# A change to a kernel

A Trainium2 kernel in raw Bass. Each change is traced through the code before it is run; then its result is given, and at the end why.

## The inputs

From the reference program:

~~~python
D_MODEL = 1024
BATCH = 1
SEQ = 512
DEPTH = 2
N_HEADS = 16
HEAD_DIM = 64
A_HEADS = 8
B_HEADS = 8
MOBA_BLOCK = 256
MOBA_TOPK = 3
MOBA_Q_CHUNK = 64
IDX_HEADS = 16
IDX_DIM = 64
DSA_TOPK_MAX = 256
DSA_Q_CHUNK = 128
DILATED_PATTERNS = ((128, 1), (512, 4), (2048, 16))
REL_BUCKETS = 32
REL_MAX_DIST = 128
D_FF = 2816
CONV_WIDTH = 3
RMS_EPS = 1e-6
DEPTH_2 = 1
CTX_LEN = 256
GRID_W = 64
BRANCH_WIDTH = 512
N_BRANCH = 3
A_KV_HEADS = 2
WINDOW = 128
B_KV_HEADS = 2
C_HEADS = 4
C_DK = 128
C_DV = 128
CHUNK = 64
BLOCK = 128
CONV_W = 3
ROPE_THETA = 10000.0
AXIS_ROPE_DIM = HEAD_DIM // 2
N_MOD = 6
EPS = 1e-6
NEG_BIG = -1e30
PROJ_SIZES = (A_HEADS * HEAD_DIM, A_KV_HEADS * HEAD_DIM, A_KV_HEADS * HEAD_DIM,
              B_HEADS * HEAD_DIM, B_KV_HEADS * HEAD_DIM, B_KV_HEADS * HEAD_DIM,
              C_HEADS * C_DK, C_HEADS * C_DK, C_HEADS * C_DK, C_HEADS * C_DV, C_HEADS * C_DV,
              N_BRANCH * D_MODEL)
PROJ_WIDTH = sum(PROJ_SIZES)
def setup_inputs(seed=0):
    out = dict(first_inputs(seed))
    for name, value in second_inputs(seed + 1).items():
        if name != "x":
            out[name + "_2"] = value
    return out
def setup_inputs(seed=0):
    import zlib
    import numpy as np
    out = dict(_drawn_inputs(seed))
    spreads = {}
    factors = {'idx_k_norm': 4.696,
     'attn_norm': 2.96,
     'final_norm': 2.809,
     'ctx_2': 4.4,
     'b_mod_2': 2.826,
     'norm_mix_2': 7.284,
     'norm_ffn_2': 9.971,
     'sink_a_2': 8.0,
     'qn_b_2': 8.0,
     'kn_b_2': 8.0,
     'gn_c_2': 8.0,
     'b_dw_2': 23.633}
    for name, (base, spread) in spreads.items():
        noise = np.random.default_rng([zlib.crc32(name.encode()), seed]).standard_normal(out[name].shape)
        drawn = base * np.exp(spread * noise) if base else spread * noise
        out[name] = jnp.asarray(drawn.astype(out[name].dtype))
    for name, factor in factors.items():
        out[name] = (out[name] * factor).astype(out[name].dtype)
    return out
~~~

## The kernel

This version passes the check below. Parts that the changes do not touch are left out, as marked.

~~~python
import math
from contextlib import ExitStack
import numpy as np
import concourse.bass as bass
from concourse import mybir
F = mybir.dt.float32
R = mybir.dt.float32r
U8 = mybir.dt.uint8
ALU = mybir.AluOpType
ACT = mybir.ActivationFunctionType
AX = mybir.AxisListType
S = 512
# ... lines 13 to 83 left out
    def up(self, step, by=1):
        self.n += by
        self.value[step] = self.n
        return self.sem, by
    def at(self, step):
        return self.sem, 0 if self.counting else self.value[step]
# ... lines 90 to 97 left out
        self.do, self.seen = do, {}
    def wait_ge(self, sem, value):
        if self.seen.get(id(sem), 0) < value:
            self.do.wait_ge(sem, value)
            self.seen[id(sem)] = value
# ... lines 103 to 106 left out
def build_in(nc, t, out, ctx):
    signals = []
    def signal(name):
        signals.append(Signal(ctx.enter_context(nc.semaphore(name))))
        return signals[-1]
# ... lines 112 to 115 left out
    def sb(name, shape, dt=F, at=None):
        n = int(np.prod(shape[1:])) * (1 if dt == U8 else 4)
        n = (n + 63) // 64 * 64
        if at is None:
            off = top[0]
            top[0] += n
        else:
            off = at
        assert off + n <= nc.sbuf_usable_end, (name, off + n)
        return nc.alloc_sbuf_tensor_at(name, list(shape), dt, offset=off)
    psum = ctx.enter_context(nc.psum_tensor("psum", [128, 4096], F))
    ps = [psum[:, i * 1024:i * 1024 + 1024] for i in range(4)]
    bank = [psum[:, i * 512:i * 512 + 512] for i in range(8)]
# ... lines 129 to 132 left out
    def in_blocks(x):
        return x.rearrange("p (i n) -> p i n", n=128)
    def turned(x):
        return x.rearrange("p (i n) -> p i n", n=128)[:, :, ::-1]
# ... lines 137 to 156 left out
    den = sb("den", [128, 16, 4])
# ... lines 158 to 165 left out
    Pr = sb("Pr", [128, 2, 2, S])
    PT = sb("PT", [128, 2, 4, S])
    mix_at = top[0]
    mixH = sb("mixH", [128, 8, S], R)
    mixL = sb("mixL", [128, 8, S], R)
# ... lines 171 to 173 left out
    kiT = Sp[:, 1, :]
    wiR = sb("wiR", [128, 4, 16])
# ... lines 176 to 182 stand in the diff
    gL = sb("gL", [128, HALF, S], R)
    cv = [sb(f"cv{i}", [128, S]) for i in range(2)]
# ... lines 185 to 195 left out
    wHx, wLx = [[sb(f"w{x}x{i}", [128, D], R, at=mark1 + (HALF * S * 4, 0)[i == 2] + 6144 + 4096 * (2 * (i % 2) + (x == "L")))
                 for i in range(3)] for x in "HL"]
# ... lines 198 to 213 left out
    nothing = sb("nothing", [128, 1])
    top[0] = hc_at + 16384
    SP = sb("SP", [128, 2, 2, 769])
# ... lines 217 to 242 left out
    kd = [sb("kd0", [128, 640]), kd1]
# ... lines 244 to 272 left out
        both = x[:, a:a + 2 * step].rearrange("p (u m) -> p u m", u=2)[:, :, 0:S]
# ... lines 274 to 280 left out
        both = PS[:, b_ - 1:b_ - 1 + 2 * 769].rearrange("p (u m) -> p u m", u=2)[:, :, 0:S:2 * b_]
# ... lines 282 to 302 left out
    d_ctx, d_band, d_lm, d_out = (signal(f"d_{x}") for x in ("ctx", "band", "lm", "out"))
    d_rope, d_park, d_back = several("d_rope", 2), signal("d_park"), several("d_back", 4)
    w_hi, w_lo, gemm = signal("w_hi"), signal("w_lo"), signal("gemm")
    ev_a, ev_v = signal("ev_a"), signal("ev_v")
    eps_s, x_s, sq_s, ss_v, ss_p, tot = (signal(x) for x in ("eps_s", "x_s", "sq_s", "ss_v", "ss_p", "tot"))
# ... lines 308 to 315 stand in the diff
    at_s, at_bz, at_i, at_m, at_x, at_r, at_p, at_t, at_c, at_pv, at_fh, at_low = (
        signal("at_" + x) for x in ("s", "bz", "i", "m", "x", "r", "p", "t", "c", "pv", "fh", "low"))
    ah_p = signal("ah_p")
    up_s, rt_mm, rt_c = signal("up_s"), signal("rt_mm"), signal("rt_c")
    cv_a, cv_v, sg_a, sg_p, gh_s, gl_s = (signal(x) for x in ("cv_a", "cv_v", "sg_a", "sg_p", "gh_s", "gl_s"))
    sg2, sgv = signal("sg2"), signal("sgv")
# ... lines 322 to 334 left out
        signal(x) for x in ("y_h", "y_lv", "y_lp", "m_g", "m_v", "m_p", "m_h", "m_l", "g_silu", "fin_s", "fin_g"))
    units = weight_units()
    at = {u: n for n, u in enumerate(units)}
# ... lines 338 to 361 left out
    def ac_high(ac, n):
        if n < len(units):
            ac.wait_ge(*d_raw[n % NR].at(n))
            if n in apart:
                ac.wait_ge(*gemm.at(at["wout", 0]))
            elif n >= NH:
                ac.wait_ge(*gemm.at(unit_before(n)))
            ac.do.activation(flat_of(wHb, n), flat_of(rawb, n), ACT.Copy).then_inc(*w_hi.up(n))
# ... lines 370 to 374 left out
    def pe_steps(pe, n, parts, group):
        H, L, kt = tiles_of(wHb, n), tiles_of(wLb, n), size(n)[0]
        if n:
            pe.wait_ge(*low_at(n))
        for k in range(kt):
            if n == 0 and k in (0, 4):
                pe.wait_ge(*(low_at(0) if k else half_lo.at(0)))
            for high, low, o, ready in parts:
                ready(k)
                pe.do.matmul(o, H[:, k, :], high(k), start=k == 0, stop=False)
                pe.do.matmul(o, H[:, k, :], low(k), start=False, stop=False)
                ins = pe.do.matmul(o, L[:, k, :], high(k), start=False, stop=k == kt - 1)
            if k == kt - 1:
                ins.then_inc(*gemm.up(n))
            if k % group == group - 1:
                yield
    def pe_unit(pe, n, *parts):
        for _ in pe_steps(pe, n, parts, size(n)[0]):
# ... lines 393 to 399 left out
    def h_part(pe, z, o):
        high, low, ready = norm_ready(pe, z, (hH, hL))
        return high, low, o, ready
    late = slice(128, S)
# ... lines 404 to 422 left out
    def ac_scale(ac, z, n, to=rs):
# ... lines 424 to 445 left out
        ins = pe.do.matmul(bank[7][:, tokens(t)], C("ones"), ssum[:, tokens(t)], start=True, stop=k == 7)
# ... lines 447 to 543 left out
    def ac_begin(ac):
        ac.wait_ge(*d_raw[0].at(0))
        ac.do.activation(flat_of(wHb, 0)[:, 0:512], flat_of(rawb, 0)[:, 0:512], ACT.Copy).then_inc(*half_hi.up(0))
        ac.do.activation(flat_of(wHb, 0)[:, 512:1024], flat_of(rawb, 0)[:, 512:1024], ACT.Copy).then_inc(*w_hi.up(0))
# ... lines 548 to 571 left out
    def ve_first_low(ve, high, low, a):
        ve.wait_ge(*high.at(0))
        ve.do.tensor_tensor(flat_of(wLb, 0)[:, a:a + 512], flat_of(rawb, 0)[:, a:a + 512],
                            flat_of(wHb, 0)[:, a:a + 512].bitcast(F), ALU.subtract).then_inc(*low.up(0))
# ... lines 576 to 582 left out
        def __init__(self, layer, u, name, index, kind, c, half=0):
# ... lines 584 to 587 left out
    def layer_units(layer):
        names = [("we", 0, "ki", 0)] + [("we", 1 + c, "qi", c) for c in range(8)] if layer == 0 else []
        for p in range(8):
            for i, kind in enumerate("qkv"):
                names.append(("we", 9 + (p // 4) * 12 + 4 * i + p % 4, kind, p) if layer == 0 else
                             ("wq1", 8 * i + p, kind, p))
        names += [(f"wo{layer}", 8 * half + m, "wo", m, half) for half in range(2) for m in range(8)]
        return [Unit(layer, u, *x) for u, x in enumerate(names)]
    fill = [layer_units(layer) for layer in range(2)]
    def qkv(layer, kind, p):
        return next(x for x in fill[layer] if x.kind == kind and x.c == p)
# ... lines 599 to 605 stand in the diff
        if x.kind == "wo":
            return x_s.at(((x.name, x.half), x.c))
        return ev_a.at(x.n)
    def layer_order(a):
        if a.layer == 1:
            out_ = [("ticks", 24)]
# ... lines 612 to 629 stand in the diff
                    next(ticks)
            elif what == "half":
# ... lines 632 to 640 stand in the diff
        for rest in (ticks, steps):
            for _ in rest:
                raise AssertionError("a layer's order is short")
    def pe_fill(pe, layer):
        def turn(x):
            pe.wait_ge(*ev_a.at(x.n))
            for i in range(4):
                ins = pe.do.transpose(x.bank[:, i * 128:i * 128 + 128], hf[x.c % 2][:, i * 128:i * 128 + 128], ident)
            ins.then_inc(*vt_mm.up((layer, x.c)))
        def mixed(half):
            def ready(k):
                pe.wait_ge(*at_low.at((attn[layer].key, 4 * half + k)))
            return lambda k: mixH[:, 4 * half + k, :], lambda k: mixL[:, 4 * half + k, :], ready
        for x in fill[layer]:
            if x.u >= (2 if layer else 4):
                pe.wait_ge(*evicted(fill[layer][x.u - 2]))
            elif layer == 1:
                pe.wait_ge(*up_s.at((0, 21, "g")))
            if x.kind == "wo":
                high, low, ready = mixed(x.half)
                part = (high, low, x.bank, ready)
            else:
                part = late_part(pe, x.bank) if x.kind == "qi" else h_part(pe, f"attn{layer}", x.bank)
            before_ = fill[layer][x.u - 1] if x.u else x
# ... lines 665 to 675 stand in the diff
                if i == 2 and layer and x.u == 2:
                    pe_factor(pe, 1)
                yield
    def ac_fill(ac, layer):
        def turn(x):
            ac.wait_ge(*vt_mm.at((layer, x.c)))
            if x.c >= 3:
                ac.wait_ge(*at_pv.at((attn[layer].key, x.c - 3)))
            ac.wait_ge(*rt_c.at(layer))
            for b in range(4):
                ins = ac.do.activation(vR[:, x.c % 3, b, :], x.bank[:, b * 128:b * 128 + 128], ACT.Identity,
                                       scale=rsT[:, b, 0:1])
            ins.then_inc(*vt_c.up((layer, x.c)))
        for x in fill[layer]:
            before_ = fill[layer][x.u - 1] if x.u else x
            for i in range(x.ticks):
                if i == (1 if x.kind == "wo" else 3) and before_.kind == "v":
                    turn(before_)
# ... lines 694 to 702 stand in the diff
                    ac_index_key(ac)
            elif x.kind == "v":
                ac.wait_ge(*gemm.at(x.n))
                if x.c >= 2:
                    ac.wait_ge(*vt_mm.at((layer, x.c - 2)))
                elif x.c == 0 and layer == 0:
                    ac.wait_ge(*ev_v.at((at["we", 0], "w")))
                ac.do.activation(hf[x.c % 2][:], x.bank, ACT.Copy).then_inc(*ev_a.up(x.n))
            ac_high(ac, x.n + 3)
            if x.kind == "wo" and x.half == 1:
                z = f"ffn{layer}"
                ac.wait_ge(*x_s.at(((x.name, 1), x.c)))
                if x.c == 0:
                    ac_last_total(ac, z)
                    ac.wait_ge(*gemm.at(qkv(layer, "v", 7).n))
# ... lines 718 to 720 left out
    def ve_fill(ve, layer):
        for x in fill[layer]:
            for i in range(x.ticks):
                if i == x.ticks // 2 and x.u:
                    ve_low(ve, fill[layer][x.u - 1].n + 3)
# ... lines 726 to 734 stand in the diff
                    ve_factor(ve, 0)
                elif x.c == 4:
                    ve_index_key(ve)
            elif x.kind in ("q", "k"):
# ... lines 739 to 745 stand in the diff
                    ve.do.scalar_tensor_tensor(turned(qT[:, x.c % 3, :]), in_blocks(x.bank), -0.125, in_blocks(rs[:]),
                                               ALU.mult, ALU.mult).then_inc(*ev_v.up(x.n))
                else:
                    ve.do.tensor_tensor(kT[:, x.c % 3, :], x.bank, rs[:], ALU.mult).then_inc(*ev_v.up(x.n))
                if layer and x.kind == "k" and x.u == 1:
# ... lines 751 to 760 left out
    def sp_fill(sp, layer):
        for x in fill[layer]:
            for i in range(x.ticks):
                if i == x.ticks // 2 and x.u:
                    sp_raw(sp, fill[layer][x.u - 1].n + 6)
                if i < x.ticks - 1:
                    yield
            if x.u == len(fill[layer]) - 1:
# ... lines 769 to 777 stand in the diff
        pe.wait_ge(*ev_v.at((at["we", 0], "t")))
# ... lines 779 to 782 left out
        ins.then_inc(*ik_t.up(0))
    def ac_index_key(ac):
        ac.wait_ge(*ev_v.at((at["we", 0], "k2")))
        ac.wait_ge(*tot.at("attn0"))
        ac.do.activation(sq[0][:], kiT, ACT.Square).then_inc(*ik_sq.up(0))
        ac.wait_ge(*ik_mm.at(0))
# ... lines 789 to 794 stand in the diff
        ve.wait_ge(*rs_s.at("attn0"))
        ve.wait_ge(*gemm.at(k))
        ve.do.tensor_tensor(kiT[0:64, :], bank[0][0:64, :], rs[0:64, :], ALU.mult).then_inc(*ev_v.up((k, "k")))
        ve.do.tensor_tensor(kiT[64:128, :], bank[0][0:64, :], rs[0:64, :], ALU.mult).then_inc(*ev_v.up((k, "k2")))
        ve.do.scalar_tensor_tensor(hf[0][64:80, :], bank[0][64:80, :], 0.25, rs[64:80, :], ALU.mult,
                                   ALU.mult).then_inc(*ev_v.up((k, "w")))
        ve.wait_ge(*ev_v.at((k, "w")))
        ve.do.tensor_tensor(turned(wit[64:80, :]), in_blocks(hf[0][64:80, :]), in_blocks(rs[64:80, :]),
                            ALU.mult).then_inc(*ev_v.up((k, "t")))
    def ve_index_key(ve):
# ... lines 805 to 810 stand in the diff
    index_items += [(3, c) for c in range(8)]
# ... lines 812 to 817 left out
    def index_bank(n):
# ... lines 819 to 826 stand in the diff
            pe.wait_ge(*ik_w.at(0))
        elif n == 1:
            pe.wait_ge(*ik_ln.at(0))
            pe.wait_ge(*rt_c.at(0))
        else:
# ... lines 832 to 840 stand in the diff
        ac.wait_ge(*sc_mm.at(n))
        if n >= 2:
            ac.wait_ge(*sc_acc.at((n - 2, 1)))
        ac.do.activation(rl[:, n % 2, :, :W], ps[index_bank(n) // 2].rearrange("p (u n) -> p u n", u=2)[:, :, :W], ACT.Relu,
                         scale=0.125).then_inc(*sc_rl.up(n))
    def ve_index(ve, n):
        i, c, W = index_item(n)
        ve.wait_ge(*sc_rl.at(n))
        ve.wait_ge(*ik_w.at(0))
        for u in range(2):
            h = 2 * c + u
            w_ = wiR[:, i, h:h + 1]
            if h == 0:
                ve.do.tensor_scalar(sco[i][:], rl[:, n % 2, u, :W], w_, None, ALU.mult).then_inc(*sc_acc.up((n, u)))
# ... lines 855 to 863 left out
    def ve_keep(ve):
        for i in range(1, 4):
            ve.wait_ge(*tk_s.at((i, "c")))
            for r_ in range(KEEP // 8):
                if r_:
                    ve.wait_ge(*tk_s.at((i, r_ - 1, "r")))
                ve.do.max(m8[:], sco[i][:]).then_inc(*tk_s.up((i, r_, "m")))
                ve.wait_ge(*tk_s.at((i, r_, "m")))
                ve.do.match_replace(sco[i][:], m8[:], sco[i][:], LOW).then_inc(*tk_s.up((i, r_, "r")))
# ... lines 873 to 879 left out
    def wide_parts(s, u):
        g, _, i = wide_at(s)
# ... lines 882 to 901 left out
    def pe_wide_turn(pe, s, n):
# ... lines 903 to 905 left out
        else:
            pe.wait_ge(*ev_a.at(unit2("q", 0, 0)))
        pe.wait_ge(*at_p.at(("wide", s, 1)))
# ... lines 909 to 912 left out
    def pe_wide(pe):
        for s in range(wide_n + 2):
            if s < wide_n:
# ... lines 916 to 918 left out
                else:
                    pe.wait_ge(*ev_a.at(unit2("q", 0, 2)))
# ... lines 921 to 924 left out
                else:
                    pe.wait_ge(*ev_a.at((at["win", 4], "ctx")))
                for u, r in wide_issue(s):
                    blocks, at0, runs = wide_parts(s, u)
                    n_, r0 = sum(runs[:r]), 64 * u
# ... lines 930 to 936 left out
                ins.then_inc(*at_s.up(("wide", s)))
            if s >= 2:
                q = s - 2
                g, c, i = wide_at(q)
                if i == 0 and q:
# ... lines 942 to 948 stand in the diff
                for k in range(nb):
# ... lines 950 to 962 left out
    def ac_wide_turn(ac, s, n):
# ... lines 964 to 968 left out
        ac.do.activation(PU[:, 4 * n:4 * n + w_, :], bank[5 + k % 2][:, :128 * w_].rearrange("p (e n) -> p e n", n=128),
                         ACT.Copy).then_inc(*at_c.up(("wide", s, n)))
    def ac_wide(ac):
        for s in range(wide_n + 2):
            if s < wide_n:
                g, c, i = wide_at(s)
                lo, hi = g, 1 + wide_width(s)
                for u in range(2):
                    h = 8 * g + 2 * c + u
                    ac.wait_ge(*at_m.at(("wide", s, u)))
                    ac.do.activation(SP[:, s % 2, u, lo:hi], SP[:, s % 2, u, lo:hi], ACT.Exp, scale=-1.0,
                                     bias=mn[:, h:h + 1, i], accum_out=den[:, h:h + 1, i]).then_inc(*at_x.up(("wide", s, u)))
# ... lines 981 to 992 left out
            if s >= 2 and (s - 2) % 4 == 3:
                q = s - 2
                g, c, _ = wide_at(q)
# ... lines 996 to 999 left out
                ac.do.activation(mixed2[:, 4 * g + c, :], bank[7], ACT.Copy).then_inc(*at_fh.up(("wide", q // 4)))
            yield
    def ve_wide(ve):
        for s in range(wide_n + 2):
            if s < wide_n:
                g, c, i = wide_at(s)
                W = wide_width(s)
                ve.wait_ge(*at_s.at(("wide", s)))
# ... lines 1008 to 1022 left out
            if s < wide_n:
                g, c, i = wide_at(s)
                W = wide_width(s)
# ... lines 1026 to 1031 left out
                for u in range(2):
                    p_ = SP[:, s % 2, u, 1:1 + W]
                    ve.do.tensor_scalar(p_, p_, den[:, h + u:h + u + 1, i], None, ALU.mult).then_inc(*at_p.up(("wide", s, u)))
# ... lines 1035 to 1038 left out
    def beside(steps, more, late=0):
        for n, _ in enumerate(steps):
            for _ in range(3 if n < 2 else 1 if n < 32 or n < 63 and n % 2 == late else 2 if n >= 64 - late else 0):
                more()
    class Pairs:
        def __init__(self, key, layer):
# ... lines 1045 to 1050 stand in the diff
                return bank[(6, 5)[u]][:, :256]
            return bank[u][:, 384:512] if i == 0 else bank[u][:, :128 * (i + 1)]
        def turns_of(self, s):
            n = self.block_of(s) + 1
            return (bank[4][:, :256] if n == 1 else ps[2]).rearrange("p (u b n) -> p u b n", u=2, n=128)[:, :, 0:n, :]
        def end_of(self, s):
# ... lines 1057 to 1062 stand in the diff
                p = s // 4
                these = (s, s + 1) if s % 4 == 0 else (s + 1, s + 2)
# ... lines 1065 to 1070 left out
                pe.wait_ge(*ev_v.at(qkv(a.layer, "q", p).n))
                pe.wait_ge(*ev_v.at(qkv(a.layer, "k", p).n))
                for q in these:
                    i = a.block_of(q)
                    for u in range(2):
# ... lines 1076 to 1082 stand in the diff
                if p >= 1:
                    pe.wait_ge(*at_low.at((a.key, p - 1)))
# ... lines 1085 to 1090 left out
                                           PT[:, u, b, 128 * b:], start=b == 0, stop=b == 3)
                ins.then_inc(*at_pv.up((a.key, p)))
# ... lines 1093 to 1100 stand in the diff
                    pe.wait_ge(*at_m.at((a.key, q + 1, 1)))
                for u in range(2):
                    for b in range(a.block_of(q) + 1):
                        ins = pe.do.transpose(a.turns_of(q)[:, u, b, :], Pr[:, q % 2, u, b * 128:b * 128 + 128], ident)
                ins.then_inc(*at_t.up((a.key, q)))
            yield
    def ac_pairs(ac, a):
        for s in range(35):
            if s < 32:
                p, i = s // 4, a.block_of(s)
                W = 128 * (i + 1)
                if s >= 2:
                    ac.wait_ge(*at_t.at((a.key, s - 2)))
                for u in range(2):
                    h = 2 * p + u
                    ac.wait_ge(*at_m.at((a.key, s, u)))
                    ac.do.activation(Pr[:, s % 2, u, :W], Sp[:, u, :W], ACT.Exp, scale=-1.0, bias=mn[:, h:h + 1, i],
                                     accum_out=den[:, h:h + 1, i]).then_inc(*at_x.up((a.key, s, u)))
            yield
            if (p := a.end_of(s - 2)) is not None:
                ac.wait_ge(*at_pv.at((a.key, p)))
                ac.do.activation(in_blocks(mixH[:, p, :]), turned(bank[7]), ACT.Copy).then_inc(*at_fh.up((a.key, p)))
            if 1 <= s <= 32:
# ... lines 1124 to 1127 left out
                    ac.wait_ge(*at_pv.at((a.key, q // 4 - 1)))
                ac.do.activation(PT[:, :, 0:i + 1, i * 128:i * 128 + 128],
# ... lines 1130 to 1139 stand in the diff
            if (p := a.end_of(s - 3)) is not None:
                ve.wait_ge(*at_fh.at((a.key, p)))
                ve.do.tensor_tensor(in_blocks(mixL[:, p, :]), turned(bank[7]), in_blocks(mixH[:, p, :]).bitcast(F),
                                    ALU.subtract).then_inc(*at_low.up((a.key, p)))
# ... lines 1144 to 1150 stand in the diff
                        ve.wait_ge(*at_x.at((a.key, s - 1, u)))
                    ve.do.tensor_tensor_reduce(Sp[:, u, :W], a.score_at(s, u), bias(h, i, s, u), 1.0, BIG, ALU.add,
                                               ALU.min, mn[:, h:h + 1, i]).then_inc(*at_m.up((a.key, s, u)))
            yield
            if s < 32:
                p, i = s // 4, a.block_of(s)
                dcol = den[:, 2 * p:2 * p + 2, i]
                ve.wait_ge(*at_x.at((a.key, s, 0)))
# ... lines 1159 to 1165 stand in the diff
            yield
    def rows_of(a):
        return 16 if a.key == "C1" else 0
    def is_masked(a, s):
        return a.key == "E0" and s >= 16 and a.block_of(s) > 0
    def sp_toeplitz(sp, a, p):
        for h in (2 * p, 2 * p + 1):
            if p >= 2:
                s = 4 * (p - 2) + 3
                sp.wait_ge(*at_m.at((a.key, s, h % 2)))
                if is_masked(a, s):
                    sp.wait_ge(*at_bz.at((a.key, s, h % 2)))
            elif a.key == "E0":
                sp.wait_ge(*d_toep.at(0))
            else:
                ffn0_done(sp)
            src = bass.AP(t["toep"].tensor, (rows_of(a) + h) * TOEP, [[1, 128], [1, 512]])
# ... lines 1183 to 1189 stand in the diff
                sp_toeplitz(sp, a, s // 4 + 1)
            yield
# ... lines 1192 to 1200 left out
    def po_masked(po, a):
        steps = [s for s in range(32) if is_masked(a, s)]
        for k, s in enumerate(steps):
            i = a.block_of(s)
            W = 128 * (i + 1)
            for u in range(2):
# ... lines 1207 to 1209 left out
                if k:
                    po.wait_ge(*at_m.at((a.key, steps[k - 1], u)))
                else:
                    po.wait_ge(*(ik_mm.at(0), tot.at("attn0"))[u])
                po.do.tensor_tensor(sq[u][:, :W], tm[h % 4][:, 384 - 128 * i:512], sco[i][:],
                                    ALU.add).then_inc(*at_bz.up((a.key, s, u)))
    def ac_last_total(ac, z):
        ac.wait_ge(*tot.at({"ffn0": "attn0", "attn1": "ffn0", "ffn1": "attn1", "ctx": "ffn1", "end1": "ctx",
                            "final": ("ffn2", 1)}[z]))
        if z == "ffn0":
            ac.wait_ge(*at_m.at(("E0", 31, 1)))
            ac.wait_ge(*ik_k.at(0))
# ... lines 1222 to 1230 left out
    def ve_add(ve, key, m, b, n):
        ve.wait_ge(*gemm.at(n))
# ... lines 1233 to 1293 left out
    def pe_ffn(pe, layer):
        up, down, z = f"up{layer}", f"dn{layer}", normed[layer]
# ... lines 1296 to 1299 left out
        for half in range(2):
# ... lines 1301 to 1321 left out
            for m in range(8):
# ... lines 1323 to 1330 left out
                steps = pe_steps(pe, at[down, half * 8 + m], [(tiles(gH), tiles(gL), bank[4 + m % 3], ready)], 1)
# ... lines 1332 to 1371 left out
        for n, _ in ns:
# ... lines 1373 to 1384 left out
        up, down, z = f"up{layer}", f"dn{layer}", normed[layer]
# ... lines 1386 to 1477 left out
    def ve_ffn(ve, layer, scale=None):
        up, down, z = f"up{layer}", f"dn{layer}", normed[layer]
# ... lines 1480 to 1564 left out
            ve.do.scalar_tensor_tensor(gc, modT[:, 8:16, 1], 1.0, M("mix2"), ALU.add, ALU.mult).then_inc(*bl.up("gc"))
# ... lines 1566 to 1598 left out
        up, down = f"up{layer}", f"dn{layer}"
# ... lines 1600 to 1641 left out
    def unit2(kind, g, c):
        return at["win", {"q": (0, 6)[g] + c, "k": (4, 10)[g], "v": (5, 11)[g]}[kind]]
# ... lines 1644 to 1688 left out
    def ac_head_square(ac, key):
        src, _, _, squares, _, _ = head_rows(key)
        ac.do.activation(squares, src, ACT.Square).then_inc(*hn_s.up(key))
    def pe_head_sum(pe, key):
        _, _, _, squares, _, b = head_rows(key)
        pe.wait_ge(*hn_s.at(key))
        pe.do.matmul(b, C("blk"), squares, start=True, stop=True).then_inc(*hn_mm.up(key))
    def ac_head_log(ac, key):
        _, _, _, _, factor, b = head_rows(key)
        ac.wait_ge(*hn_mm.at(key))
        ac.do.activation(factor, b, ACT.Ln, scale=1.0 / 64, bias=eps_t[:, 0:1]).then_inc(*hn_ln.up(key))
# ... lines 1700 to 1702 left out
        ac.do.activation(factor, factor, ACT.Exp, scale=-0.5).then_inc(*hn_rs.up(key))
    def ve_head(ve, key):
        src, _, gain, _, factor, _ = head_rows(key)
# ... lines 1706 to 1708 left out
    def pe_tile(pe, n, part, k, last=False, tell=None):
        high, low, o, ready = part
        H, L, kt = tiles_of(wHb, n), tiles_of(wLb, n), size(n)[0]
# ... lines 1712 to 1714 left out
        ins = pe.do.matmul(o, L[:, k, :], high(k), start=False, stop=k == kt - 1)
# ... lines 1716 to 1742 left out
                    pe_tile(pe, n, h_part(pe, "mix2", bank[2 * i]), k, k == KD - 1)
        pe.wait_ge(*ev_a.at((ns[0], "ctx")))
        for k, _ in enumerate(pe_steps(pe, unit2("v", 1, 0), [h_part(pe, "mix2", bank[0]), c_part(pe, bank[1][:, :CTX])], 1)):
# ... lines 1746 to 1753 left out
        for k, _ in enumerate(pe_steps(pe, unit2("q", 0, 0), [h_part(pe, "mix2", bank[6])], 1)):
# ... lines 1755 to 1758 left out
        for k, _ in enumerate(pe_steps(pe, unit2("q", 0, 1), [h_part(pe, "mix2", bank[0])], 1)):
# ... lines 1760 to 1762 left out
        for k, _ in enumerate(pe_steps(pe, unit2("q", 0, 2), [h_part(pe, "mix2", bank[2])], 1)):
            if k == 3:
                pe.wait_ge(*t6_c.at((1, 1)))
        for _ in pe_steps(pe, unit2("q", 0, 3), [h_part(pe, "mix2", bank[1])], 1):
# ... lines 1767 to 1777 left out
    def ac_query(ac, g, c, b):
        n = unit2("q", g, c)
        ac.wait_ge(*gemm.at(n))
        if g:
            rotated(ac, ("q", 0, c))
            ac.wait_ge(*rp_c.at(("q", 0, c)))
        ac.do.activation(qtmp[c], bank[b], ACT.Copy, scale=(-0.125, 1.0)[g]).then_inc(*ev_a.up(n))
# ... lines 1785 to 1814 left out
    def ve_block2(ve):
        ve.wait_ge(*mod_last(47))
        ve.do.scalar_tensor_tensor(gm, modT[:, 8:16, 0], 1.0, M("mix2"), ALU.add, ALU.mult).then_inc(*bl.up("gm"))
# ... lines 1818 to 1830 left out
        for k in range(KD):
            ve.wait_ge(*x_s.at((("dn1", 1), k)))
            if k >= 2:
                ve.wait_ge(*hl_v.at(("mix2", k - 2)))
            ve.do.scalar_tensor_tensor(hf[k % 2][:], xt(k), sc1[:, 48 + k:49 + k], rr[:], ALU.mult,
                                       ALU.mult).then_inc(*hf_s.up(("mix2", k)))
# ... lines 1837 to 1857 left out
    def ve_stream(ve, a, b):
        ve.wait_ge(*rs_s.at("end1"))
# ... lines 1860 to 1864 left out
        for key in ropes2:
            po_rope(po, key)
    def sp_block2(sp):
# ... lines 1868 to 1883 left out
        for c in range(4):
            sp_raw(sp, unit2("q", 1, c) + 6)
            if c < 3:
                sp_rope(sp, ("q", 1, c))
        sp.wait_ge(*x_s.at(("fin1", 7)))
# ... lines 1889 to 1899 stand in the diff
    def pe_query_tick(pe, c, i):
        if i == 1:
            pe.wait_ge(*(hn_ln.at(("q", 1, c - 1)) if c else ev_a.at(unit2("q", 0, 3))))
            pe_head_sum(pe, ("q", 1, c))
    def ac_queries(ac):
# ... lines 1905 to 1911 stand in the diff
                    ac_head_square(ac, ("q", 1, c))
# ... lines 1913 to 1937 left out
    def g_begin(lane):
        lane.wait_ge(*at_pv.at(("wide", wide_n - 1)))
        lane.wait_ge(*at_fh.at(("wide", wide_n // 4 - 1)))
        lane.wait_ge(*at_p.at(("wide", wide_n - 1, 1)))
    def g_order():
        out_ = [("ticks", 0, 2), ("sc", 0, 0), ("fa", 0, 1), ("fb", 0, 0), ("ticks", 0, 2), ("fv", 0, 1), ("sc", 0, 1),
                ("silu", 0), ("ke", 0, 0), ("kd", 0, 0), ("fb", 0, 1), ("ke", 0, 1), ("kd", 0, 1), ("ticks", 0, 4), ("v6", 0),
                ("ticks", 0, 99)]
        for h in range(4):
            def ticks_(n, last):
                return ("ticks", h + 1, n if h < 3 else last)
            def split(*cs):
                return [(x, c) for c in cs for x in ("yh", "yl")] if h == 3 else []
            def opens(*xs):
                return [(x, h + 1, d) for x, d in xs] if h < 3 else []
            out_ += [("rest", h), ("d", h, 0), ("x", h, 0), ("kt", h, 0), ("kt", h, 1), ("d", h, 2), ticks_(3, 3)]
            out_ += [("w", h, 0), ("x", h, 2), ticks_(5, 5), ("kv", h, 0), ("kv", h, 1), ("w", h, 1), ("state", h, 0)]
            out_ += [("tail", h - 1), ("yc", h - 1)] if h else []
            out_ += [ticks_(2, 1)]
            out_ += [("use", h, 0), ("d", h, 3), ("w", h, 2), ticks_(2, 3), ("x", h, 3)]
            out_ += [("use", h, 1), ("cp", h, 0), ("d", h, 4), ("w", h, 3), ("state", h, 1), *split(0), ticks_(4, 4), ("x", h, 4)]
# ... lines 1959 to 1967 stand in the diff
            out_ += [("ticks", h + 1, 99)]
        return out_
# ... lines 1970 to 1978 left out
        return bank[1] if gate_of[n] in (0, 2) else bank[0]
# ... lines 1980 to 1988 left out
        return ev_a.at(n if what in "qsg" else (n, "ctx"))
    def pe_heads(pe, h):
        if h == 0:
            yield from pe_queries(pe)
            pe.wait_ge(*ev_a.at(unit2("q", 1, 3)))
        for n, what in fill_units(h):
# ... lines 1995 to 2004 left out
                for i, _ in enumerate(pe_steps(pe, n, [h_part(pe, "mix2", bank[0])], 2)):
# ... lines 2006 to 2009 left out
                yield from pe_steps(pe, n, [h_part(pe, "mix2", gate_bank(n))], 1)
            else:
                yield from pe_steps(pe, n, [h_part(pe, "mix2", bank[0]), c_part(pe, bank[1][:, :CTX])], 1)
    def ac_heads(ac, h):
        if h == 0:
            yield from ac_queries(ac)
        for n, what in fill_units(h):
# ... lines 2017 to 2022 left out
            ac.wait_ge(*gemm.at(n))
# ... lines 2024 to 2052 left out
        for n, what in fill_units(h):
# ... lines 2054 to 2061 left out
    def ticks(gens, make, lane, h, n):
        if h not in gens:
            gens[h] = make(lane, h)
        for _ in range(n):
# ... lines 2066 to 2383 left out
        for n, _ in fill_units(0)[-3:]:
# ... lines 2385 to 2388 left out
    def pe_merge(pe):
# ... lines 2390 to 2404 left out
        steps = [pe_steps(pe, at["wout", m], [(tiles(mH), lambda k: mLs[k][:], bank[4 + m], lambda k: pe.wait_ge(*m_l.at(k)))], 1)
# ... lines 2406 to 2456 left out
    def ve_merge(ve):
# ... lines 2458 to 2480 left out
        for m in range(6):
            n = at["wout", m]
            ve.wait_ge(*gemm.at(n))
# ... lines 2484 to 2495 left out
    def po_merge(po):
        for n, (m, br) in enumerate(MERGE):
# ... lines 2498 to 2502 left out
            if br == 2:
# ... lines 2504 to 2507 left out
                po.do.tensor_tensor(mLs[m][:], accs[m], mH[:, m, :].bitcast(F), ALU.subtract).then_inc(*m_l.up(m))
# ... lines 2509 to 2529 left out
    def tensor_program(pe):
        pe.wait_ge(*warm_s.at(0))
# ... lines 2532 to 2538 stand in the diff
        pe_block2(pe)
        gens = {}
        beside(pe_wide(pe), lambda: ticks(gens, pe_heads, pe, 0, 1))
# ... lines 2542 to 2544 left out
    def scalar_program(ac):
# ... lines 2546 to 2559 left out
        for m in (6, 7):
            ac.wait_ge(*x_s.at((("dn2", 1), m)))
            ac_half_square(ac, "final", m, 1)
            for k in range(7) if m == 6 else (7,):
                ac.wait_ge(*sq_s.at(("final", k, 1) if k >= 6 else ("final", k)))
                x_ = xt(k)[:, tokens(1)]
                ac.do.activation(x_, x_, ACT.Copy, scale=M("final2", k, k + 1)).then_inc(*fin_g.up(k))
# ... lines 2567 to 2617 left out
        for n, _ in fill_units(0)[:-3]:
# ... lines 2619 to 2636 left out
    def _(e):
        sync_program(Lane(e))
    @blk.tensor
    def _(e):
        tensor_program(Lane(e))
    @blk.vector
    def _(e):
        vector_program(Lane(e))
    @blk.scalar
    def _(e):
        scalar_program(Lane(e))
    @blk.gpsimd
    def _(e):
# ... lines 2650 to 2700 left out
def lay(i):
# ... lines 2702 to 2727 left out
    we = g["w_in_even"][0]
# ... lines 2729 to 2761 left out
~~~

## The check

Each version is built for the chip and then run in the instruction-level simulator with its race detector on. The run must end, and the outputs must be finite and agree with the reference within bounds. A version can fail by a data race, a semaphore race, a deadlock, NaN or inf, wrong values, a read of memory that it has not written, or a refusal by the build. The simulator fills memory that was never written with NaN and refuses most reads of bytes that still belong to an earlier tile.

## Change 1, to the kernel above

~~~diff
--- before.py
+++ after.py
@@ -176,7 +176,8 @@
     rsT = sb("rsT", [128, 4, 16])
     sco = [None] + [sb(f"sco{i}", [128, 128 * (i + 1)]) for i in range(1, 4)]
     m8 = sb("m8", [128, 8])
-    qiA, qiB = [sb(f"qi{i}", [128, 4, S], at=mix_at + 16384 * i + 8192) for i in range(2)]
+    qiS = [sb(f"qi{c}", [128, 2, 384], R, at=mix_at + 3072 * c) for c in range(8)]
+    kiH, kiL = [sb(f"ki{x}", [128, S], R, at=mix_at + 24576 + 2048 * (x == "L")) for x in "HL"]
     rl, wit = Pr, Sp[:, 0, :]
     top[0] = mark1
     gH = sb("gH", [128, HALF, S], R)
@@ -308,8 +309,8 @@
     rs_ln, rs_s, hf_s, hh_s, hs_s, hl_v, hl_p = (
         signal(x) for x in ("rs_ln", "rs_s", "hf_s", "hh_s", "hs_s", "hl_v", "hl_p"))
     tab, tab_v = signal("tab"), signal("tab_v")
-    ik_sq, ik_mm, ik_ln, ik_rs, ik_k, ik_t, ik_w = (
-        signal(x) for x in ("ik_sq", "ik_mm", "ik_ln", "ik_rs", "ik_k", "ik_t", "ik_w"))
+    ik_sq, ik_mm, ik_ln, ik_rs, ik_k, ik_h, ik_l, ik_t, ik_w = (
+        signal(x) for x in ("ik_sq", "ik_mm", "ik_ln", "ik_rs", "ik_k", "ik_h", "ik_l", "ik_t", "ik_w"))
     sc_mm, sc_rl, sc_acc, tk_s = signal("sc_mm"), signal("sc_rl"), signal("sc_acc"), signal("tk_s")
     vt_mm, vt_c = signal("vt_mm"), signal("vt_c")
     at_b = signal("at_b")
@@ -599,7 +600,7 @@
     def evicted(x):
         if x.kind == "ki":
             return ev_v.at((x.n, "w"))
-        if x.kind in ("q", "k") or x.kind == "qi" and x.c % 2 == 0:
+        if x.kind in ("q", "k", "qi"):
             return ev_v.at(x.n)
         if x.kind == "v":
             return vt_c.at((x.layer, x.c))
@@ -612,18 +613,17 @@
             per = [(3, 3)] * 28 + [(2, 2)] * 6 + [(0, 0)]
             last = 8 + 32
         else:
-            out_ = [("ticks", 54)]
+            out_ = [("ticks", 58)]
             for n in range(24):
-                out_ += [("ticks", 1)] + ([("scores", n)] if n % 2 == 0 else [])
-                out_ += [("index", n), ("ticks", 1)] + ([("keep", 1)] if n >= 11 else [])
+                out_ += [("ticks", 1), ("index", n), ("ticks", 1)] + ([("keep", 1)] if 11 <= n < 16 else [])
             out_.append(("ticks", 2))
-            per = [(4, 3)] * 10 + [(3, 3)] * 14 + [(2, 2)] * 6 + [(2, 1)] * 4 + [(0, 0)]
+            per = [(4, 3)] * 6 + [(3, 3)] * 18 + [(2, 2)] * 6 + [(2, 1)] * 4 + [(0, 0)]
             last = 2 + 32
         for s, (n, m) in enumerate(per):
-            keep = [("keep", 2 + s % 2)] if a.layer == 0 and s < 16 else []
+            keep = [("keep", ((3, 3, 3, 3, 3, 3, 3, 3, 3, 3, 3, 3, 3, 3, 3, 2))[s])] if a.layer == 0 and s < 16 else []
             out_ += [("half", s), ("ticks", n), ("half", s)] + keep + [("ticks", m)]
         return out_ + [("ticks", last)]
-    def follow(a, ticks, steps, index=None, keep=None, scores=None):
+    def follow(a, ticks, steps, index=None, keep=None):
         for what, n in layer_order(a):
             if what == "ticks":
                 for _ in range(n):
@@ -632,9 +632,6 @@
                 next(steps)
             elif what == "index" and index is not None:
                 index(n)
-            elif what == "scores" and scores is not None:
-                for i in range(n, n + 2):
-                    scores(i)
             elif what == "keep" and keep is not None:
                 for _ in range(n):
                     next(keep, None)
@@ -665,11 +662,11 @@
             for i, _ in enumerate(pe_steps(pe, x.n, [part], 1)):
                 if i == (1 if x.kind == "wo" else 3) and before_.kind == "v":
                     turn(before_)
-                if i == 1 and x.kind == "qi" and x.c == 1:
+                if i == 5 and x.kind == "qi" and x.c == 1:
                     pe_first_norm(pe)
-                if i == 3 and x.kind == "qi" and x.c == 2:
+                if i == 5 and x.kind == "qi" and x.c == 2:
                     pe_factor(pe, 0)
-                if i == 7 and x.kind == "qi" and x.c == 4:
+                if i == 3 and x.kind == "qi" and x.c == 5:
                     pe_index_key(pe)
                 if i == 1 and layer and x.u == 1:
                     pe_total(pe, "attn1", S)
@@ -694,9 +691,10 @@
                 if i < x.ticks - 1:
                     yield
             if x.kind == "qi":
-                if x.c % 2:
-                    ac.wait_ge(*gemm.at(x.n))
-                    ac.do.activation(turned(qi(x.c)[:, late]), in_blocks(x.bank[:, late]), ACT.Copy).then_inc(*ev_a.up(x.n))
+                ac.wait_ge(*gemm.at(x.n))
+                for u in range(2):
+                    r_ = slice(64 * u, 64 * u + 64)
+                    ac.do.activation(turned(qiS[x.c][r_, u, :]), in_blocks(x.bank[r_, late]), ACT.Copy).then_inc(*ev_a.up((x.n, u)))
                 if x.c == 1:
                     ac_scale(ac, "attn0", S)
                 elif x.c == 4:
@@ -726,9 +724,11 @@
                 if i < x.ticks - 1:
                     yield
             if x.kind == "qi":
-                if x.c % 2 == 0:
-                    ve.wait_ge(*gemm.at(x.n))
-                    ve.do.tensor_copy(turned(qi(x.c)[:, late]), in_blocks(x.bank[:, late])).then_inc(*ev_v.up(x.n))
+                for u in range(2):
+                    r_, other = slice(64 * u, 64 * u + 64), slice(64 - 64 * u, 128 - 64 * u)
+                    ve.wait_ge(*ev_a.at((x.n, u)))
+                    ve.do.tensor_tensor(turned(qiS[x.c][other, u, :]), in_blocks(x.bank[r_, late]),
+                                        turned(qiS[x.c][r_, u, :].bitcast(F)), ALU.subtract).then_inc(*ev_v.up((x.n, u) if u == 0 else x.n))
                 if x.c == 1:
                     ve_index_factors(ve)
                 elif x.c == 2:
@@ -739,7 +739,7 @@
                 ve.wait_ge(*gemm.at(x.n))
                 ve.wait_ge(*rs_s.at(f"attn{layer}"))
                 if x.c >= 3:
-                    ve.wait_ge(*at_s.at((attn[layer].key, 4 * (x.c - 3) + 2)))
+                    ve.wait_ge(*at_s.at((attn[layer].key, 4 * (x.c - 3) + 3)))
                 elif layer and x.u == 0:
                     ffn0_done(ve)
                 if x.kind == "q":
@@ -769,9 +769,10 @@
                 sp_raw(sp, x.n + 6)
             if x.kind == "qi" and x.c == 2:
                 sp_table(sp)
+            elif x.kind == "qi" and x.c == 5:
+                sp_toeplitz(sp, E0, 0)
+                sp_toeplitz(sp, E0, 1)
             yield
-    def qi(c):
-        return (qiA, qiB)[c // 4][:, c % 4, :]
     def pe_index_key(pe):
         pe.wait_ge(*ik_sq.at(0))
         pe.do.matmul(bank[6], C("blk"), sq[0][:], start=True, stop=True).then_inc(*ik_mm.up(0))
@@ -789,6 +790,8 @@
         ac.do.activation(ssum[:], bank[6], ACT.Ln, scale=1.0 / 64, bias=eps_t[:, 0:1]).then_inc(*ik_ln.up(0))
         ac.wait_ge(*ik_ln.at(0))
         ac.do.activation(ssum[:], ssum[:], ACT.Exp, scale=-0.5).then_inc(*ik_rs.up(0))
+        ac.wait_ge(*ik_k.at(0))
+        ac.do.activation(kiH[:], kiT, ACT.Copy).then_inc(*ik_h.up(0))
     def ve_index_factors(ve):
         ve_table(ve)
         k = at["we", 0]
@@ -805,6 +808,9 @@
         ve.wait_ge(*ik_rs.at(0))
         ve.wait_ge(*ev_v.at((at["we", 0], "k2")))
         ve.do.scalar_tensor_tensor(kiT, kiT, M("idxk"), ssum[:], ALU.mult, ALU.mult).then_inc(*ik_k.up(0))
+        ve.wait_ge(*ik_h.at(0))
+        ve.wait_ge(*ik_k.at(0))
+        ve.do.tensor_tensor(kiL[:], kiT, kiH[:].bitcast(F), ALU.subtract).then_inc(*ik_l.up(0))
         ve.wait_ge(*ik_t.at(0))
         ve.do.tensor_copy(wiR[:].rearrange("p a b -> p (a b)"), bank[5][:, 0:64]).then_inc(*ik_w.up(0))
     index_items = [(1, c) for c in range(7)] + [(2, 0), (2, 1), (2, 2), (1, 7)] + [(2, c) for c in range(3, 8)]
@@ -819,8 +825,8 @@
         return (4, 6, 0)[n % 3]
     def pe_index(pe, n):
         i, c, W = index_item(n)
-        pe.wait_ge(*ik_k.at(0))
-        pe.wait_ge(*(ev_v, ev_a)[c % 2].at(at["we", 1 + c]))
+        pe.wait_ge(*ik_l.at(0))
+        pe.wait_ge(*ev_v.at(at["we", 1 + c]))
         if n >= 3:
             pe.wait_ge(*sc_rl.at(n - 3))
         elif n == 0:
@@ -832,9 +838,9 @@
             pe.wait_ge(*ev_v.at((at["we", 0], "t")))
             pe.wait_ge(*ev_v.at(at["we", 1]))
         for u in range(2):
-            r0 = 64 * u
-            ins = pe.do.matmul(bank[index_bank(n) + u][:, :W], qi(c)[r0:r0 + 64, i * 128:i * 128 + 128],
-                               kiT[r0:r0 + 64, :W], start=True, stop=True)
+            o, q_ = bank[index_bank(n) + u][:, :W], qiS[c][:, u, i * 128 - 128:i * 128]
+            pe.do.matmul(o, q_, kiH[:, :W], start=True, stop=False)
+            ins = pe.do.matmul(o, q_, kiL[:, :W], start=False, stop=True)
         ins.then_inc(*sc_mm.up(n))
     def ac_index(ac, n):
         W = index_item(n)[2]
@@ -942,7 +948,7 @@
                     pe.wait_ge(*at_fh.at(("wide", q // 4 - 1)))
                 pe.wait_ge(*t6_c.at((g, 0)))
                 pe.wait_ge(*t6_c.at((g, 1)))
-                pe.wait_ge(*rs_ln.at("end1"))
+                pe.wait_ge(*ev_a.at(unit2("q", 1, 0)))
                 pe.wait_ge(*at_c.at(("wide", q, len(wide_groups(q)) - 1)))
                 parts = [wide_parts(q, u)[0] for u in range(2)]
                 nb = len(parts[0])
@@ -1045,6 +1051,8 @@
             self.key, self.layer, self.n = key, layer, 32
         def block_of(self, s):
             return (3, 1, 2, 0)[s % 4]
+        def scored(self, s):
+            return at_s.at((self.key, s if s % 4 < 2 else s // 4 * 4 + 3))
         def score_at(self, s, u):
             i = self.block_of(s)
             if i == 1:
@@ -1057,6 +1065,8 @@
             return s // 4 if 0 <= s < 32 and s % 4 == 3 else None
     E0, C1 = Pairs("E0", 0), Pairs("C1", 1)
     attn = (E0, C1)
+    def shared(a, s):
+        return () if a.layer else (0, 1) if s < 16 else (1,)
     def pe_pairs(pe, a):
         for s in range(35):
             if s < 32 and s % 4 < 2:
@@ -1076,7 +1086,7 @@
                         r0 = 64 * u
                         ins = pe.do.matmul(a.score_at(q, u), qT[r0:r0 + 64, p % 3, i * 128:i * 128 + 128],
                                            kT[r0:r0 + 64, p % 3, :128 * (i + 1)], start=True, stop=True)
-                    if q == these[0]:
+                    if q == s:
                         ins.then_inc(*at_s.up((a.key, q)))
                 ins.then_inc(*at_s.up((a.key, these[1])))
             if (p := a.end_of(s - 2)) is not None:
@@ -1093,8 +1103,8 @@
             yield
             if 1 <= s <= 32:
                 q = s - 1
-                pe.wait_ge(*at_p.at((a.key, q, 0)))
-                pe.wait_ge(*(ah_p if a.layer == 0 else at_p).at((a.key, q, 1)))
+                for u in range(2):
+                    pe.wait_ge(*(ah_p if u in shared(a, q) else at_p).at((a.key, q, u)))
                 if q:
                     pe.wait_ge(*at_c.at((a.key, q - 1)))
                 if q % 4 == 0:
@@ -1130,10 +1140,11 @@
                                  a.turns_of(q), ACT.Copy).then_inc(*at_c.up((a.key, q)))
             if s < 32 and a.layer == 0:
                 i = a.block_of(s)
-                p_ = Pr[:, s % 2, 1, :128 * (i + 1)]
-                h = 2 * (s // 4) + 1
                 ac.wait_ge(*at_r.at((a.key, s)))
-                ac.do.activation(p_, p_, ACT.Identity, scale=den[:, h:h + 1, i]).then_inc(*ah_p.up((a.key, s, 1)))
+                for u in shared(a, s):
+                    h = 2 * (s // 4) + u
+                    p_ = Pr[:, s % 2, u, :128 * (i + 1)]
+                    ac.do.activation(p_, p_, ACT.Identity, scale=den[:, h:h + 1, i]).then_inc(*ah_p.up((a.key, s, u)))
             yield
     def ve_pairs(ve, a, bias):
         for s in range(35):
@@ -1144,7 +1155,7 @@
             if s < 32:
                 p, i = s // 4, a.block_of(s)
                 W = 128 * (i + 1)
-                ve.wait_ge(*at_s.at((a.key, s)))
+                ve.wait_ge(*a.scored(s))
                 for u in range(2):
                     h = 2 * p + u
                     if s:
@@ -1159,7 +1170,9 @@
                 ve.wait_ge(*at_x.at((a.key, s, 1)))
                 ve.do.reciprocal(dcol, dcol).then_inc(*at_r.up((a.key, s)))
                 ve.wait_ge(*at_r.at((a.key, s)))
-                for u in range(1 if a.layer == 0 else 2):
+                for u in range(2):
+                    if u in shared(a, s):
+                        continue
                     h = 2 * p + u
                     p_ = Pr[:, s % 2, u, :128 * (i + 1)]
                     ve.do.tensor_scalar(p_, p_, den[:, h:h + 1, i], None, ALU.mult).then_inc(*at_p.up((a.key, s, u)))
@@ -1183,7 +1196,7 @@
             sp.do.dma_start(tm[h % 4][:], src).then_inc(*d_tm[h % 4].up((a.key, h), 16))
     def sp_tiles(sp, a):
         for s in range(35):
-            if s == 0:
+            if s == 0 and a.layer:
                 sp_toeplitz(sp, a, 0)
                 sp_toeplitz(sp, a, 1)
             elif s % 4 == 1 and 5 <= s < 28:
@@ -1889,11 +1902,12 @@
         sp.do.dma_start(t["park"], XT[:]).then_inc(*d_park.up(0, 16))
         sp_rope(sp, ("q", 1, 3))
     def pe_queries(pe):
-        pe.wait_ge(*ev_a.at(unit2("q", 0, 1)))
         for c in range(4):
-            if c:
-                pe.wait_ge(*ev_a.at(unit2("q", 1, c - 1)))
-            for i, _ in enumerate(pe_steps(pe, unit2("q", 1, c), [h_part(pe, "mix2", bank[0])], 2)):
+            if c == 0:
+                pe.wait_ge(*rs_ln.at("end1"))
+            else:
+                pe.wait_ge(*ev_a.at(unit2("q", 1, c - 1) if c > 1 else unit2("q", 0, 1)))
+            for i, _ in enumerate(pe_steps(pe, unit2("q", 1, c), [h_part(pe, "mix2", bank[0 if c else 7])], 2)):
                 if c:
                     pe_query_tick(pe, c - 1, i)
                 yield
@@ -1905,7 +1919,7 @@
         for c in range(4):
             for i in range(4):
                 if i == 3:
-                    ac_query(ac, 1, c, 0)
+                    ac_query(ac, 1, c, 0 if c else 7)
                     ac_high(ac, unit2("q", 1, c) + 3)
                     ac.wait_ge(*ev_a.at(unit2("q", 1, c)))
                     ac.wait_ge(*hn_mm.at(query_before(("q", 1, c))))
@@ -1959,9 +1973,9 @@
             out_ += [("use", h, 2), ("cp", h, 1), ("w", h, 4), ("d", h, 5), ("qe", h), *split(1), ticks_(2, 4), ("x", h, 5)]
             out_ += [("use", h, 3), ("cp", h, 2), ("w", h, 5), ("d", h, 6), *split(2), ticks_(3, 4), ("x", h, 6)]
             out_ += [("use", h, 4), ("cp", h, 3), ("w", h, 6), ("d", h, 7), ("qa", h), *split(3), ticks_(3, 4), ("x", h, 7)]
-            out_ += [("use", h, 5), ("cp", h, 4), ("w", h, 7), *opens(("fa", 0)), *split(4), ticks_(2, 4)]
+            out_ += [("use", h, 5), ("cp", h, 4), ("w", h, 7), *opens(("fa", 0)), ticks_(2, 4)]
             out_ += [("use", h, 6), ("cp", h, 5), *opens(("fv", 0), ("fa", 1), ("sc", 0)), ticks_(3, 3)]
-            out_ += [("use", h, 7), ("cp", h, 6), *opens(("fb", 0), ("ke", 0), ("kd", 0)), *split(5), ticks_(2, 2), ("cp", h, 7), ticks_(1, 1)]
+            out_ += [("use", h, 7), ("cp", h, 6), *opens(("fb", 0), ("ke", 0), ("kd", 0)), ticks_(2, 2), ("cp", h, 7), *split(4, 5), ticks_(1, 1)]
             out_ += [*opens(("fv", 1)), ("out", h), ("o", h), *opens(("sc", 1)), *split(6, 7), ticks_(3, 2)]
             out_ += [*opens(("fb", 1), ("ke", 1), ("kd", 1)), ticks_(1, 0)]
             out_ += [("v6", h + 1), ("tsum", h)] if h < 3 else [("tsum", h), ("tail", h), ("yc", h)]
@@ -2532,7 +2546,7 @@
         for i in range(3):
             ins = pe.do.matmul(bank[7], ssum[:, 0:128], ssum[:], start=True, stop=True)
         ins.then_inc(*warm_p.up(0))
-        follow(E0, pe_fill(pe, 0), pe_pairs(pe, E0), scores=lambda n: pe_index(pe, n))
+        follow(E0, pe_fill(pe, 0), pe_pairs(pe, E0), lambda n: pe_index(pe, n))
         pe_ffn(pe, 0)
         follow(C1, pe_fill(pe, 1), pe_pairs(pe, C1))
         pe_ffn(pe, 1)
~~~

### Trace

1. The hunks in order.
- `qiA, qiB` become eight R tiles `qiS[c]` [128, 2, 384] at `mix_at + 3072*c`, plus `kiH, kiL` at `mix_at + 24576` and 2048 beyond.
- New semaphores `ik_h`, `ik_l`.
- `evicted` uses `ev_v` for every qi.
- `layer_order` has new tick and keep counts. `scores` is dropped.
- `pe_fill` moves first_norm, factor and index_key.
- The qi eviction is split into an ACT high part and a DVE low part.
- The q/k slot wait becomes `4*(c-3)+3`.
- E0's first toeplitz loads move to qi c == 5.
- `ac_index_key` and `ve_index_key` make kiH and kiL.
- `pe_index` does two R matmuls per head.
- In wide, the bank 7 wait changes. `scored` is new in Pairs, and `shared` is new below it. Splits 4 and 5 move in `g_order`. PE passes index positionally.

2. Sizes. One qiS tile is 2*384*4 = 3072 bytes, a multiple of 64. Eight take 0..24576, kiH 24576..26624, kiL 26624..28672. mixH and mixL together take 2*16384 = 32768 bytes, so all fits inside them. Does mixH for p = 0 overwrite qiS while scores still read it? ACT's mixH write waits `at_pv`, which PE issues after all 24 index items in its own program. Matmuls complete in program order per the Trainium skill's TensorE page. mixL waits `at_fh`. This closes. Bytes 0..8192 and 16384..24576 were not in qiA or qiB; whether an unprinted early buffer shares them cannot be seen.

3. Eviction of qi c, u = 0: ACT writes rows 0:64 of plane 0 and signals `(x.n, 0)`. DVE waits that, reads bank rows 0:64 and the high part, and writes rows 64:128 of plane 0. Meanwhile ACT u = 1 reads bank rows 64:128 and writes rows 64:128 of plane 1. The SBUF planes differ. Is the PSUM bank shared at the same time? The PSUM page names bank x quadrant as the collision unit; 0:64 and 64:128 are different quadrants. Then DVE u = 1 reads rows 64:128 after `(x.n, 1)`, when ACT is finished with the bank. PE reuses the bank after `ev_v.at(x.n)`, which DVE u = 1 raises, so both readers are covered.

4. Operands. `turned` of a 384-column plane gives 3 blocks, matching `in_blocks(x.bank[r_, late])`. Both DVE inputs start at the same partition, one in PSUM and one in SBUF. The output starts 64 partitions away, a shift that kiT[64:128] from bank[0][0:64] also makes. Only one input is in PSUM.

5. Values. For head u, plane u holds high in its own half and low in the other. kiT holds k in both halves ("k" and "k2" writes), so kiH and kiL are duplicated. Contraction over 128 rows gives (qh + ql)·kh, then (qh + ql)·kl, which sums to q·k. Block i uses columns `i*128-128`, i = 1..3, or 0..384. The first matmul has start=True, the second accumulates. Two heads use separate banks. The values hold.

6. Index key chain. ACT at c = 4 raises `ik_sq` and waits `ik_mm`. PE now issues it at c = 5, i = 3, tick 52. Can PE reach that? Unit u = 6 waits `evicted` of u = 4 (c = 3), already behind ACT and DVE. Its high weights were queued at unit 3 and its low weights at unit 4, both earlier. Then ACT raises `ik_rs`, DVE `ik_k`, ACT `ik_h`, DVE `ik_l`, and DVE waits `ik_t`, which the same PE call supplies from `ev_v "t"` of c = 1. No cycle. The added DVE read of kiT waits `ik_k`, so the same-engine read after write is covered.

7. The earlier PE calls. first_norm at c = 1, i = 5 still comes before gemm of c = 1, which ACT awaits before `ac_scale`. factor at c = 2, i = 5 comes before the c = 2 tail of ACT and DVE. Neither makes a backward wait on the printed lines.

8. Ticks. Old: 54+48+2 = 104 and 10*7+14*6+6*4+4*3 = 190, total 294. New: 58+48+2 = 108 and 6*7+18*6+24+12 = 186, total 294. The order's assertion is met equally. Index n falls at tick 59+2n: n = 0 at 59, with `ik_w` from about tick 52; n = 6 (c = 6) at 71, evicted at 64; n = 10 (c = 7) at 79, evicted at 72; n = 23 at 105. Banks cycle (4, 6, 0) with `sc_rl.at(n-3)`. No deadlock from losing the lookahead: each ACT index awaits the same-position PE item.

9. Keep. Old calls: 13+40 = 53. New: 5+15*3+2 = 52. Does one fewer leave `ve_keep` unfinished before s = 16, where the masked bias needs sco? The generator's yields are in omitted lines, so the needed count cannot be formed. The visible start points hold: item (1,7) is n = 10, and keep begins at 11. Five calls stay inside i = 1 unless it is very short. This stays a residual risk.

10. Pairs. At s = 4p PE signals 4p and 4p+1. At s = 4p+1, `these` = (4p+2, 4p+3), `q == s` never holds, and only 4p+3 is signalled. `scored(4p+2)` gives 4p+3, as does 4p+3. The fill wait asks for `4*(c-3)+3`, which exists, and covers block 0's use of qT too. First trip s = 0, middle s = 18 -> 19, last s = 31 all resolve. Both scores of a pair are issued in one PE step, so DVE's longer wait cannot starve PE.

11. Shared scaling. E0, s < 16: ACT scales u = 0 and 1 after `at_r`, DVE skips both, PE waits `ah_p` for both. s >= 16: u = 1 only, with u = 0 on `at_p`. C1: DVE does both. `at_r` follows `at_x`, so the ACT in-place rewrite is ordered after its exp. Slot reuse at s+2 waits `at_t`.

12. Toeplitz at SP c = 5: `d_toep` is awaited, and heads 0..3 take tm[0..3] once. Consumers wait `d_tm` or are unprinted. tm's address is unprinted, so whether the move crosses an alias is undecidable here.

13. q(1,0) in bank 7. PE waits `rs_ln end1` first, then four ticks of `pe_steps` finish it; `beside` gives 6 ticks over the first two steps. Wide's first bank 7 accumulation at s = 2 now waits `ev_a` of that unit, already issued. ACT's copy is at its fourth tick, and it needs gemm of the same unit. c = 1 takes bank 0 after `ev_a` of q(0,1), c = 2 after q(1,1). PE's head sum at c = 1, i = 1 (tick 6) needs ACT tick 4. Ordered.

14. `g_order`: splits 4 and 5 only move later, past cp 7 and before "out", still ahead of 6 and 7. Every follower of the order sees the same sequence. Consumers are unprinted.

15. Weighing. No printed line gives a certain fault. The riskiest new access is DVE's low-part write beside ACT's second copy on the same bank, closed by `ve.wait_ge(*ev_a.at((x.n, u)))` and the quadrant split. What remains is unseen aliasing under mix_at or tm, and the keep count. The forecast is a pass.

Verdict before the run: it passes the check (chance of passing: 72 in 100).

### Result

The version passed the check. It also gave the right result on a Trainium2 chip.

## Why change 1 passed

A near version failed with a data race:

~~~text
PsumBankConflict: PSUM bank conflict (core 0): DVE READ(psum) and the earlier PE WRITE(psum) both use PSUM bank 0, partitions 0-31, and nothing orders them: the earlier instruction is PE instruction #467 and engine DVE is only synchronized with PE instructions through #466.
Prior Instruction I-1699 :  PE Matmult out=[dt.float32@psum_set+384:[[4096, 128], [1, 128]]] in=[dt.float32@kT_87_set:[[1536, 64], [1, 128]], dt.float32@qT_86_set:[[1536, 64], [1, 128]]] start_tensor_calc=True stop_tensor_calc=True tile_size=(64, 128) tile_position=(0, 0) 
[cut]
~~~

From that version to this one:

~~~diff
--- before.py
+++ after.py
@@ -740,5 +740,5 @@
                 ve.wait_ge(*rs_s.at(f"attn{layer}"))
                 if x.c >= 3:
-                    ve.wait_ge(*at_s.at((attn[layer].key, 4 * (x.c - 3) + 2)))
+                    ve.wait_ge(*at_s.at((attn[layer].key, 4 * (x.c - 3) + 3)))
                 elif layer and x.u == 0:
                     ffn0_done(ve)
@@ -770,4 +770,7 @@
             if x.kind == "qi" and x.c == 2:
                 sp_table(sp)
+            elif x.kind == "qi" and x.c == 5:
+                sp_toeplitz(sp, E0, 0)
+                sp_toeplitz(sp, E0, 1)
             yield
     def pe_index_key(pe):
@@ -1049,4 +1052,6 @@
         def block_of(self, s):
             return (3, 1, 2, 0)[s % 4]
+        def scored(self, s):
+            return at_s.at((self.key, s if s % 4 < 2 else s // 4 * 4 + 3))
         def score_at(self, s, u):
             i = self.block_of(s)
@@ -1082,5 +1087,5 @@
                         ins = pe.do.matmul(a.score_at(q, u), qT[r0:r0 + 64, p % 3, i * 128:i * 128 + 128],
                                            kT[r0:r0 + 64, p % 3, :128 * (i + 1)], start=True, stop=True)
-                    if q == these[0]:
+                    if q == s:
                         ins.then_inc(*at_s.up((a.key, q)))
                 ins.then_inc(*at_s.up((a.key, these[1])))
@@ -1151,5 +1156,5 @@
                 p, i = s // 4, a.block_of(s)
                 W = 128 * (i + 1)
-                ve.wait_ge(*at_s.at((a.key, s)))
+                ve.wait_ge(*a.scored(s))
                 for u in range(2):
                     h = 2 * p + u
@@ -1192,5 +1197,5 @@
     def sp_tiles(sp, a):
         for s in range(35):
-            if s == 0:
+            if s == 0 and a.layer:
                 sp_toeplitz(sp, a, 0)
                 sp_toeplitz(sp, a, 1)
~~~

The riskiest place is the order of PE and DVE on banks 0 and 1. `score_at` puts block 0 in `bank[u][:, 384:512]` and block 2 in `bank[u][:, :384]`: one bank. At s = 4p+1 PE writes both, as steps 4p+2 (block 2) and 4p+3 (block 0).

The near version signalled after `these[0]`, so in E0 at p = 0 DVE could read block 2 for 4p+2 while PE wrote block 0. The message names a 128-column PE write at psum+384 in bank 0, #467, with DVE synchronized only through #466. Its reader is likely the step 4p+2 `tensor_tensor_reduce` for u = 0.

Here `if q == s` signals nothing between the two, and `scored(4p+2)` waits for 4p+3, raised after the last matmul. The fill wait moves to `4 * (x.c - 3) + 3` because 4p+2 is no longer recorded. For s = 4p the early signal stays harmless: block 3 uses banks 0 and 1, block 1 banks 6 and 5.

The rule is the PSUM page's: two engines must be ordered by bank × quadrant, disjoint columns included; the message applies it. The original passed with the early signal. The printed lines do not pin its protection; likely other DVE waits, met at the old tick counts, covered those matmuls.

The trace in hindsight. Step 10 holds the deciding lines: "only 4p+3 is signalled" and `scored(4p+2)` giving 4p+3. It showed that every wait resolves but not why the signal moved, since it never compared the columns of blocks 0 and 2 in `score_at`. The PSUM hazard was weighed in step 3, at the qi eviction, instead. The totals recount: 294 ticks both ways, 53 keep calls before and 52 now. Steps 2, 9, 12 and 14 rested partly on left-out lines; the pass settles for the simulator the aliasing, the keep count, the `tm` move and the later splits, and the chip run gave the right result too.

To carry over. When a signal between two PE matmul groups is moved, removed or relied on, map each group to its PSUM bank and quadrants: if the later group writes the bank and quadrant that the waiting engine reads, and PE does not wait for that read first, that engine's waits must cover the later group too, even at disjoint columns.
